# A change to a kernel

A Trainium2 kernel in raw Bass. Each change is traced through the code before it is run; then its result is given, and at the end why.

## The inputs

From the reference program:

~~~python
D_MODEL = 1024
BATCH = 1
SEQ = 512
DEPTH = 1
DEC_BATCH = 8
DEC_SEQ = 4
PAST_LEN = 1024
PAGE_SIZE = 128
EPS = 1e-6
NEG_INF = -1e30
FORCE_SCORE = 1e4
GDN_HEADS = 4
GDN_DK = 128
GDN_DV = 128
GDN_CONV = 4
GDN_CHUNK = 64
NSA_HEADS = 8
NSA_KV_HEADS = 2
NSA_HD = 64
NSA_GROUP = NSA_HEADS // NSA_KV_HEADS
CMP_BLOCK = 32
SEL_BLOCK = 64
SEL_TOPK = 16
WINDOW = 512
SEL_QBLOCK = 64
WIN_QBLOCK = 128
N_KV_STREAMS = 4
REL_BUCKETS = 32
REL_MAX_DIST = 2048
PEER_HEADS = 8
PEER_NKEYS = 128
PEER_EXPERTS = PEER_NKEYS * PEER_NKEYS
PEER_QDIM = 128
PEER_TOPK = 16
PEER_TBLOCK = 256
GDN_QK = GDN_HEADS * GDN_DK
GDN_V = GDN_HEADS * GDN_DV
GDN_CONV_CH = 2 * GDN_QK + GDN_V
NSA_Q = NSA_HEADS * NSA_HD
NSA_KV = NSA_KV_HEADS * NSA_HD
MIX_WIDTH = GDN_V + NSA_Q
OFF_CONV = 0
OFF_Z = OFF_CONV + GDN_CONV_CH
OFF_B = OFF_Z + GDN_V
OFF_A = OFF_B + GDN_HEADS
OFF_NQ = OFF_A + GDN_HEADS
OFF_NKV = OFF_NQ + NSA_Q
OFF_NWIN = OFF_NKV + N_KV_STREAMS * NSA_KV
~~~

The reference program's inputs, by name, type and shape:

~~~text
x_prompt: float32 [1, 512, 1024]
x_sample: float32 [8, 4, 1024]
cache_nsa_kv: float32 [1, 80, 128, 4, 2, 64]
page_table: int32 [8, 8]
state_win_kv: float32 [1, 8, 512, 2, 2, 64]
state_conv: float32 [1, 8, 3, 1536]
state_gdn: float32 [1, 8, 4, 128, 128]
norm1: float32 [1, 1024]
w_in: float32 [1, 1024, 3360]
gdn_conv_w: float32 [1, 4, 1536]
gdn_a_log: float32 [1, 4]
gdn_dt_bias: float32 [1, 4]
gdn_norm: float32 [1, 128]
nsa_q_norm: float32 [1, 64]
nsa_k_norm: float32 [1, 3, 64]
rel_bias: float32 [32, 8]
w_o: float32 [1, 1024, 1024]
norm2: float32 [1, 1024]
peer_wq: float32 [1, 1024, 1024]
peer_subkeys: float32 [1, 8, 2, 128, 64]
peer_u: float32 [1, 16384, 1024]
peer_v: float32 [1, 16384, 1024]
~~~

## The kernel

This version passes the check below. Parts that the changes do not touch are left out, as marked.

~~~python
from contextlib import ExitStack
import math
import numpy as np
import concourse.bass as bass
from concourse import mybir
F32 = mybir.dt.float32
BF16 = mybir.dt.bfloat16
U32 = mybir.dt.uint32
I32 = mybir.dt.int32
ALU = mybir.AluOpType
ACT = mybir.ActivationFunctionType
AX = mybir.AxisListType
P = 128
D_MODEL = 1024
KD = D_MODEL // P
SEQ = 512
DEC_BATCH = 8
DEC_SEQ = 4
NSAMP = DEC_BATCH * DEC_SEQ
TOK = SEQ + NSAMP
TILES = SEQ // P + 1
ROWS = [P] * (TILES - 1) + [NSAMP]
EPS = 1e-6
NEG = -1e30
GH = 4
CONV_CH = 1536
CT = CONV_CH // P
TAPS = 4
# ... lines 29 to 32 left out
CS = TAPS - 1 + DEC_SEQ
# ... lines 34 to 36 left out
        self.eng, self.sem, self.n = eng, sem, 0
# ... lines 38 to 43 left out
class scope:
    def __init__(self, nc, ctx, tag, side="left", light=False):
        self.nc, self.ctx, self.tag, self.sems, self.side, self.light = nc, ctx, tag, [], side, light
        ctx.callback(self.close)
    def sb(self, name, shape, dtype=F32):
        return self.ctx.enter_context(self.nc.sbuf_tensor(f"{self.tag}_{name}", shape, dtype, side=self.side))
    def ps(self, name, shape, dtype=F32):
        return self.ctx.enter_context(self.nc.psum_tensor(f"{self.tag}_{name}", shape, dtype))
    def sem(self, name):
        self.sems.append(self.nc.alloc_semaphore(f"{self.tag}_{name}"))
        return self.sems[-1]
    def close(self):
        if self.sems:
            self.nc.clear_and_free_semaphores(self.sems)
            self.nc.all_engine_barrier(sem_only=self.light)
def project_stage(nc, I, O, S):
    with ExitStack() as ctx:
# ... lines 61 to 67 stand in the diff
        sq = a.sb("sq", [P, TILES])
        ms = a.sb("ms", [P, TILES])
        rt = a.sb("rt", [P, TILES])
        rstd = a.sb("rstd", [P, TILES])
        tp = [a.ps(f"tp{i}", [P, 4, P]) for i in range(2)]
        acc = [a.ps(f"acc{i}", [P, 512]) for i in range(4)]
        accs = [a.ps(f"accs{i}", [P, 512]) for i in range(2)]
        HALF = TOK // 2
# ... lines 76 to 127 left out
        def _(dve):
            def normalise(m):
# ... lines 130 to 134 left out
                dve.reciprocal(rstd[0:r, m:m + 1], rt[0:r, m:m + 1]).then_inc(rstd_ok, 1)
                dve.wait_ge(rstd_ok, m + 1)
                if m == 0:
                    dve.wait_ge(gain_in, 16)
                dve.scalar_tensor_tensor(out=xs[0:r, m % 2, :], in0=x[0:r, m % 2, :],
                                         scalar=rstd[0:r, m:m + 1], in1=gain[0:r, :],
                                         op0=ALU.mult, op1=ALU.mult).then_inc(xs_ok, 1)
# ... lines 142 to 148 stand in the diff
                if kind == "t" and c == 0 and m + 1 < TILES:
                    normalise(m + 1)
                if kind == "t" and j % 2 == 1:
                    dve.wait_ge(mm_ok, j + 1)
                    n = min(512, COLS - c)
                    dve.tensor_copy(S.h_tok[0:ROWS[m], m, c:c + n],
                                    acc[j % 4][0:ROWS[m], 0:n]).then_inc(out_v, 1)
# ... lines 156 to 165 left out
        def _(pe):
# ... lines 167 to 179 left out
            for j, (kind, m, c) in enumerate(jobs):
# ... lines 181 to 184 left out
                if kind == "t":
                    n = min(512, COLS - c)
                    pe.wait_ge(tp_used, 2 * m + 2)
# ... lines 188 to 194 stand in the diff
                    n = c // 4
                    if c % 4 == 0:
                        pe.wait_ge(wc_in[n % 2], 16 * (n // 2 + 1))
                    if c >= 2:
# ... lines 199 to 207 stand in the diff
SAMPLE_LEVELS = int(math.log2(DEC_SEQ))
# ... lines 209 to 307 left out
        tailc_ok, tail_T, tailr_ok, stored = (a.sem(n) for n in ("tailc_ok", "tail_T", "tailr_ok", "stored"))
# ... lines 309 to 394 left out
def delta_stage(nc, I, O, S):
    NP = TILES - 1
    SM = TILES - 1
    QS = P ** -0.5
    with ExitStack() as ctx:
# ... lines 400 to 408 left out
        gl = a.sb("gl", [P, NP, GH])
# ... lines 410 to 416 stand in the diff
        bc = lambda x, r, n: x.unsqueeze(2).to_broadcast([r, GH, n])
        hb = lambda x, r, n: x.unsqueeze(1).to_broadcast([r, GH, n])
# ... lines 419 to 421 left out
        flat, at = S.conv_in[:, :, :].rearrange("p c w -> p (c w)"), DEC_BATCH * GH * P
# ... lines 423 to 425 left out
        small_in, s0_in, stored = a.sem("small_in"), a.sem("s0_in"), a.sem("stored")
        dv_chain, pl_chain, ac_chain = a.sem("dv_chain"), a.sem("pl_chain"), a.sem("ac_chain")
        (nrm_e, root_ok, gates_in, exp_ok, g_ok, gc_mm, gc_ok, egc_ok, fac_ok) = (a.sem(n) for n in (
            "nrm_e", "root_ok", "gates_in", "exp_ok", "g_ok", "gc_mm", "gc_ok", "egc_ok", "fac_ok"))
# ... lines 430 to 434 left out
        (kd_ok, ks_mm, r_ok, vn_mm, vn_sb, ds_mm, st_ok, o1_ok, o_ok, yq_ok, ss_ok) = (a.sem(n) for n in (
            "kd_ok", "ks_mm", "r_ok", "vn_mm", "vn_sb", "ds_mm", "st_ok", "o1_ok", "o_ok", "yq_ok", "ss_ok"))
        (x_ok, kdx_ok, sds_mm, sst_ok, rst_ok, zg_ok, og_ok, ogT_mm, og_out) = (a.sem(n) for n in (
            "x_ok", "kdx_ok", "sds_mm", "sst_ok", "rst_ok", "zg_ok", "og_ok", "ogT_mm", "og_out"))
        items = [(lv, m) for lv in range(1, LEVELS) for m in (range(TILES) if lv < SAMPLE_LEVELS else range(NP))]
        before = [max([i for i in range(q) if items[i][1] == items[q][1]], default=None) if q else None
                  for q in range(len(items))]
# ... lines 442 to 573 left out
        def _(act):
# ... lines 575 to 604 left out
            for n, m in enumerate(scan):
# ... lines 606 to 609 left out
                act.activation(Y[0:r, n % 2, :, :], pb[2][0:r, :, :], ACT.Copy).then_inc(vn_sb, 1)
                act.wait_ge(o_ok, n + 1)
# ... lines 612 to 617 left out
            act.activation(v["rst"][:, :, :], v["ss"][:, :, :], ACT.Sqrt).then_inc(rst_ok, 1)
# ... lines 619 to 625 stand in the diff
            pool.memset(kx[:, :, :, :], 0.0).then_inc(x_ok, 1)
# ... lines 627 to 812 left out
NH = 8
HD = 64
# ... lines 815 to 825 left out
SEQS = 2
# ... lines 827 to 835 left out
    rows = np.concatenate([np.asarray(rel), np.full((1, NH), NEG, np.float32)]).astype(np.float32)
    at = buckets()
# ... lines 838 to 841 left out
    bias_p = laid(h, d, d >= 0).reshape(P, NH * SEQ)
# ... lines 843 to 845 left out
    bias_s = laid(h, d, d >= 0)
    c = np.arange(WIN)[None, :]
    d = WIN + t - c
    return dict(bias_p=bias_p, bias_s=bias_s, bias_w=laid(h, d, d <= WIN))
def keys_stage(nc, I, O, S, scratch):
    NG = 18
    W = NG * HD
    with ExitStack() as ctx:
        a = scope(nc, ctx, "ky")
        gq, gk = a.sb("gq", [P, HD]), a.sb("gk", [P, 3, HD])
        gain = a.sb("gain", [P, NG, HD])
# ... lines 857 to 862 left out
# ... lines 863 to 869 stand in the diff
# ... lines 870 to 873 left out
# ... lines 874 to 884 stand in the diff
            sp.wait_ge(gate_out, 16 * DEC_SEQ)
            for t in range(DEC_SEQ):
# ... lines 887 to 893 stand in the diff
                sp.dma_start(O["kv_rows_prompt"][0, 0, rows].rearrange("t s g d -> t (s g d)"),
                             S.h_tok[:, m, C_KV:C_WIN]).then_inc(stored, 16)
                sp.dma_start(O["win_prompt"][0, 0, rows].rearrange("t s g d -> t (s g d)"),
                             S.h_tok[:, m, C_WIN:C_G]).then_inc(stored, 16)
            sp.wait_ge(hn_ok, TILES)
            sp.dma_start(O["kv_rows_sample"][0].rearrange("b t s g d -> (b t) (s g d)"),
                         S.h_tok[0:NSAMP, TILES - 1, C_KV:C_WIN]).then_inc(stored, 16)
# ... lines 901 to 908 stand in the diff
            dve.wait_ge(gains_in, 32)
            step(dve.memset(gain[:, :, :], 1.0))
# ... lines 911 to 916 left out
            dve.wait_ge(gex_ok, 2)
# ... lines 918 to 1028 left out
def attend_prompt_stage(nc, I, O, S, ex, m, n0, n1):
    nk, nb, nt = (m + 1) * P, 4 * (m + 1), m + 1
    at = lambda i: n0 + int((n1 - n0) * i / (NH + 2))
    with ExitStack() as ctx:
        a = scope(nc, ctx, f"a{m}", light=True)
        lg = a.sb("lg", [P, 2, 2, nk])
# ... lines 1035 to 1041 stand in the diff
        p_s = [a.ps(f"p_s{i}", [P, SEQ]) for i in range(2)]
        p_t = [a.ps(f"p_t{i}", [P, 4, P]) for i in range(2)]
# ... lines 1044 to 1046 left out
        c_mm, c_lg, c_e, c_ok, ct_mm, ct_ok, cpv_mm, c_out, o_ok, oT_mm = (a.sem(n) for n in (
# ... lines 1048 to 1055 left out
        def _(sp):
            if m == 0:
                sp.dma_start(table[:, :], I["page_table"].rearrange("b n -> (b n)").unsqueeze(0)
# ... lines 1059 to 1065 stand in the diff
        def _(pool):
# ... lines 1067 to 1071 left out
        def _(pe):
            def scores(h):
                g, j = h // PH, h % PH
                rows = slice(g * HD, (g + 1) * HD)
# ... lines 1076 to 1125 left out
        def _(dve):
            step = Chain(dve, chain)
            if m == 0:
                dve.wait_ge(table_in, 16)
                dve.wait_ge(row_ok, 1)
# ... lines 1131 to 1136 stand in the diff
            l = lc[:, :, 0:nb]
# ... lines 1138 to 1141 left out
            dve.tensor_tensor(l, l, mc[:, :].unsqueeze(2).to_broadcast([P, NH, nb]), ALU.subtract).then_inc(c_lg, 1)
# ... lines 1143 to 1151 left out
            def copy_turned(h):
# ... lines 1153 to 1156 left out
                dve.tensor_copy(pt[:, h % 2, 1, :, :], p_t[1][:, 0:nt, :]).then_inc(t_ok, 1)
# ... lines 1158 to 1161 left out
            step(dve.tensor_scalar(cf[:, 2, :], sm[:, 2, :], 1e-30, None, ALU.max))
# ... lines 1163 to 1169 stand in the diff
                    logits(i)
# ... lines 1171 to 1174 left out
            dve.wait_ge(pv_mm, NH)
            dve.wait_ge(e_ok, 2 * NH)
# ... lines 1177 to 1179 left out
            for br in range(2):
                last = dve.tensor_tensor(oc[:, br, :, :], p_o[br][:, :, :],
                                         cf[:, br, :].unsqueeze(2).to_broadcast([P, NH, HD]), ALU.mult)
# ... lines 1183 to 1189 stand in the diff
            l = lc[:, :, 0:nb]
# ... lines 1191 to 1193 left out
            act.activation(pct[:, :], p_t[0][:, 1, :], ACT.Copy).then_inc(ct_ok, 1)
            def exps(h):
                act.wait_ge(nm_ok, h + 1)
                for br in range(2):
                    act.activation(lg[:, h % 2, br, :], lg[:, h % 2, br, :], ACT.Exp,
                                   bias=nm[:, h, br:br + 1], accum_out=sm[:, br, h:h + 1]).then_inc(e_ok, 1)
            def copy_turned(h):
# ... lines 1201 to 1205 left out
                act.activation(pt[:, h % 2, 0, :, :], p_t[0][:, 0:nt, :], ACT.Copy).then_inc(t_ok, 1)
            for i in range(NH + 2):
# ... lines 1208 to 1210 left out
                if 1 <= i <= NH:
# ... lines 1212 to 1218 stand in the diff
    NQB, GROUPS_OF = SEQS, DEC_BATCH // SEQS
    R = 32 * NQB
# ... lines 1221 to 1224 left out
    at = lambda bb, i: n0 + int((n1 - n0) * (bb + i) / GROUPS_OF)
    with ExitStack() as ctx:
# ... lines 1227 to 1243 left out
        p_t = [a.ps(f"p_t{i}", [P, 4, P]) for i in range(2)]
# ... lines 1245 to 1249 left out
        s_mm, c_mm, c_lg, c_e, pn_ok, imp_mm, nm_ok, e_ok, pv_mm, o_ok = (a.sem(n) for n in (
            "s_mm", "c_mm", "c_lg", "c_e", "pn_ok", "imp_mm", "nm_ok", "e_ok", "pv_mm", "o_ok"))
# ... lines 1252 to 1276 left out
        def _(pe):
# ... lines 1278 to 1300 left out
            for bb in range(GROUPS_OF):
# ... lines 1302 to 1333 left out
                for b in range(NQB):
                    rows = slice(32 * b, 32 * b + 32)
# ... lines 1336 to 1346 left out
                pe.wait_ge(o_ok, bb + 1)
                pe.transpose(p_t[0][:, 0, 0:R], o2[:, :], S.ident[0:R, 0:R]).then_inc(a_mm, 1)
                ex.pe(pe, at(bb, 1))
# ... lines 1350 to 1355 stand in the diff
                                       S.other_seq[0:R, 0:NQB].unsqueeze(2).to_broadcast([R, NQB, DEC_SEQ]),
                                       S.bias_s[0:R, PAST:PAST + DEC_SEQ].unsqueeze(1)
# ... lines 1358 to 1423 left out
        def _(act):
            for bb in range(GROUPS_OF):
                ex.act(act, at(bb, 0.3))
                act.wait_ge(c_lg, bb + 1)
                act.activation(lc[:, :], lc[:, :], ACT.Exp, bias=nm[:, 0:1], accum_out=sm[:, 0:1]).then_inc(c_e, 1)
                ex.act(act, at(bb, 0.45))
                act.wait_ge(nm_ok, bb + 1)
                act.activation(ls[:, :], ls[:, :], ACT.Exp, bias=nm[:, 1:2], accum_out=sm[:, 1:2]).then_inc(e_ok, 1)
                act.activation(lw[:, :], lw[:, :], ACT.Exp, bias=nm[:, 2:3], accum_out=sm[:, 2:3]).then_inc(e_ok, 1)
                ua = A_USES * bb
                act.wait_ge(a_mm, ua + 1)
                act.activation(pts[:, 0:4, :], p_t[0][:, :, 0:R], ACT.Copy).then_inc(a_ok, 1)
                act.wait_ge(a_mm, ua + 2)
# ... lines 1437 to 1447 stand in the diff
            act.wait_ge(a_ok, A_USES * GROUPS_OF)
            act.sem_inc(ex.mixed, 1)
PEERS = 8
KEYS = 128
TOPK = 16
PICKS = PEERS * TOPK
FAR = -3e38
# ... lines 1455 to 1463 stand in the diff
        self.I, self.O, self.S = I, O, S
        a = scope(nc, ctx, "ex", side="right", light=True)
        self.uv = a.sb("uv", [P, SLOTS, 2 * D_MODEL])
        self.xn = a.sb("xn", [P, 2, D_MODEL])
        self.hres = a.sb("hres", [P, 2, D_MODEL])
# ... lines 1469 to 1472 left out
        self.dots, self.ge = (a.sb(n, [P, 2, BATCH]) for n in ("dots", "ge"))
# ... lines 1474 to 1480 stand in the diff
        self.dot_ok, self.ge_ok, self.w_ok, self.diag_ok, self.v_used, self.y_ok = (a.sem(n) for n in (
            "dot_ok", "ge_ok", "w_ok", "diag_ok", "v_used", "y_ok"))
# ... lines 1483 to 1490 stand in the diff
        m = min(n // P, TILES - 1)
# ... lines 1492 to 1500 left out
    def last(self, m):
# ... lines 1502 to 1569 left out
    def act(self, act, upto):
        for n in range(self.n_act, upto):
            b = n // BATCH
            if n < UNITS and n % BATCH == BATCH - 1:
                act.wait_ge(self.dot_ok, BATCH * (b + 1))
                if b >= 2:
                    act.wait_ge(self.w_ok, b - 1)
                act.activation(self.ge[:, b % 2, :], self.dots[:, b % 2, :], ACT.Gelu).then_inc(self.ge_ok, 1)
            j = n - D_LAG
            if 0 <= j < UNITS and not self.on_dve(j):
                m, k = self.tile(j)
                i = sum(not self.on_dve(i) for i in range(j))
                act.wait_ge(self.w_ok, j // BATCH + 1)
                if i == 0:
                    act.wait_ge(self.spread_ok, 1)
                if i >= D_SLOTS:
                    act.wait_ge(self.v_used, i - D_SLOTS + 1)
                r = ROWS[m]
                shape = self.S.ident[:, :] if m < TILES - 1 else self.spread[:, :]
                act.activation(self.diag[:, i % D_SLOTS, 0:r], shape, ACT.Copy,
                               scale=self.w[:, j // BATCH % 4, j % BATCH:j % BATCH + 1]).then_inc(self.diag_ok, 1)
        self.n_act = max(upto, self.n_act)
    def pe(self, pe, upto):
        for n in range(self.n_pe, upto):
            j = n - C_LAG
            if 0 <= j < UNITS and not self.on_dve(j):
                m, k = self.tile(j)
                ours = [i for i in range(self.last(m) - self.size(m), self.last(m)) if not self.on_dve(i)]
                r, s = ROWS[m], j % SLOTS
                i = sum(not self.on_dve(i) for i in range(j))
                pe.wait_ge(self.diag_ok, i + 1)
                pe.wait_ge(self.uv_in[s], 16 * (j // SLOTS + 1))
                if j == ours[0] and m >= 1:
                    pe.wait_ge(self.y_ok, m)
                for half in range(2):
                    c = D_MODEL + half * 512
                    mm = pe.matmul(self.out[0:r, half, :], self.diag[:, i % D_SLOTS, 0:r],
                                   self.uv[:, s, c:c + 512], start=(j == ours[0]), stop=(j == ours[-1]))
                mm.then_inc(self.v_used, 1)
        self.n_pe = max(upto, self.n_pe)
    def weights(self, sp, upto):
        for c in range(self.n_ring, min(upto, CHUNKS * TILES)):
            k, s = c % CHUNKS, c % W_SLOTS
            w = self.I["w_o"][0] if k < KD else self.I["peer_wq"][0]
            if c >= W_SLOTS:
                sp.wait_ge(self.ring_used, c - W_SLOTS + 1)
            sp.dma_start(self.ring[:, s, :], w[k % KD * P:(k % KD + 1) * P, :]).then_inc(self.ring_in[s], 16)
# ... lines 1617 to 1620 left out
    def store(self, sp, m):
        dst = self.O["y_prompt"][0, m * P:(m + 1) * P, :] if m < TILES - 1 else \
            self.O["y_sample"].rearrange("b t d -> (b t) d")
        sp.wait_ge(self.y_ok, m + 1)
# ... lines 1625 to 1638 stand in the diff
        n0 = n1
    return out
SHARE = shares()
def route_stage(nc, I, O, S, ex, m, n0, n1):
# ... lines 1643 to 1656 stand in the diff
        val = a.sb("val", [P, 2 * heads, TOPK])
        where = a.sb("where", [P, 2 * heads, TOPK], U32)
        wf = a.sb("wf", [P, 2, heads, TOPK])
        top = a.sb("top", [P, heads, TOPK])
        pos = a.sb("pos", [P, heads, TOPK], U32)
# ... lines 1662 to 1674 stand in the diff
        psc = [[b[c][:, :].rearrange("p (h n) -> p h n", n=KEYS) for c in range(2)] for b in (acc, pq)]
        scs = big[:, :].rearrange("p (h c n) -> p h c n", c=2, n=KEYS)
        mm_ok, h_ok, sq_ok, ms_ok, root_ok, xn_ok, tp_mm, xnT_ok = (a.sem(n) for n in (
            "mm_ok", "h_ok", "sq_ok", "ms_ok", "root_ok", "xn_ok", "tp_mm", "xnT_ok"))
        q_mm, qa_ok, qv_ok, qT_mm, qT_ok, sc_mm, sc_ok, top_ok, exp_ok = (a.sem(n) for n in (
            "q_mm", "qa_ok", "qv_ok", "qT_mm", "qT_ok", "sc_mm", "sc_ok", "top_ok", "exp_ok"))
        chain = a.sem("chain")
# ... lines 1682 to 1687 stand in the diff
            if m >= 1:
                ex.load_x(sp, m)
            ex.weights(sp, CHUNKS * (m + 1) + W_SLOTS)
            if sample:
                sp.wait_ge(sc_ok, 4)
                for i in range(QUADRANTS):
                    rows = slice(i * NSAMP, (i + 1) * NSAMP)
                    sp.dma_start(sc[rows, :, :].rearrange("p i n -> p (i n)"), big[0:r, 512 * i:512 * i + 512])\
                        .then_inc(sc_in, 16)
                for i in range(1, QUADRANTS):
                    rows = slice(i * NSAMP, (i + 1) * NSAMP)
                    sp.dma_start(ex.xn[rows, par, :], xn).then_inc(ex.spread_in, 16)
                sp.wait_ge(sc_in, 16 * QUADRANTS)
# ... lines 1701 to 1707 stand in the diff
                    for part in range(2):
# ... lines 1709 to 1730 stand in the diff
# ... lines 1731 to 1733 left out
            if m == 0:
                pe.wait_ge(ex.keys_in, 16)
            pe.wait_ge(qT_ok, 2)
            pe.wait_ge(h_ok, 1)
            for n in range(2):
                for j in range(4):
                    for c in range(2):
                        rows = slice(c * HD, (c + 1) * HD)
# ... lines 1742 to 1746 left out
        def _(dve):
            step = Chain(dve, chain)
# ... lines 1749 to 1755 stand in the diff
                c = slice(part * 512, part * 512 + 512)
                last = dve.tensor_tensor(hres[:, c], acc[part][0:r, :], hres[:, c], ALU.add)
            last.then_inc(h_ok, 1)
            dve.wait_ge(sq_ok, 1)
# ... lines 1760 to 1778 stand in the diff
                    for i in range(n):
                        last = dve.max(vals(i)[:, lo:lo + 8], src(i))
# ... lines 1781 to 1783 left out
                    for i in range(n):
                        last = dve.max_index(places(i)[:, lo:lo + 8], vals(i)[:, lo:lo + 8], src(i))
                    step(last)
                    if lo == 0:
                        ex.dve(dve, at3(1))
                        for i in range(n):
                            last = dve.match_replace(src(i), vals(i)[:, 0:8], src(i), FAR)
                        step(last)
                ex.dve(dve, at3(2))
            def picks(g, since, until):
                part = lambda f: at(since + (until - since) * f)
                gate = ex.gate[:, par, heads * TOPK * g:heads * TOPK * (g + 1)].rearrange("p (h k) -> p h k", h=heads)
                pick = ex.pick[:, par, heads * TOPK * g:heads * TOPK * (g + 1)].rearrange("p (h k) -> p h k", h=heads)
# ... lines 1797 to 1802 stand in the diff
                step(dve.tensor_tensor(cand[:, :, :, :], v[:, :, 0, :].unsqueeze(3).to_broadcast(shape),
                                       v[:, :, 1, :].unsqueeze(2).to_broadcast(shape), ALU.add))
                best(lambda h: top[:, h, :], heads, lambda h: cand[:, h, :, :].rearrange("p a b -> p (a b)"),
                     lambda h: pos[:, h, :], lambda i: part(0.4 + 0.1 * (i + 1)))
                if m >= 2 and g == 0:
                    ex.wait_used(dve, ex.last(m - 2) - 1)
                    ex.wait_used(dve, ex.last(m - 2) - 2)
                    ex.wait_used(dve, ex.last(m - 2) - 3)
                step(dve.tensor_tensor(gate, top[:, :, :], top[:, :, 0:1].to_broadcast([P, heads, TOPK]), ALU.subtract))
                dve.sem_inc(top_ok, 1)
                step(dve.tensor_scalar(half[:, 0, :, :], pos[:, :, :], 4, None, ALU.logical_shift_right))
                step(dve.tensor_scalar(half[:, 1, :, :], pos[:, :, :], TOPK - 1, None, ALU.bitwise_and))
                step(dve.tensor_copy(halff[:, :, :, :], half[:, :, :, :]))
                for c in range(2):
                    step(dve.tensor_tensor(cand[:], halff[:, c, :, :].unsqueeze(3).to_broadcast(shape),
                                           S.index16[:, :].unsqueeze(1).unsqueeze(1).to_broadcast(shape), ALU.is_equal))
                    step(dve.tensor_tensor(cand[:], cand[:], wf[:, c, :, :].unsqueeze(2).to_broadcast(shape), ALU.mult))
                    step(dve.tensor_reduce(eid[:, c, :, :], cand[:], AX.X, ALU.add))
                    ex.dve(dve, part(0.8 + 0.1 * c))
                dve.wait_ge(exp_ok, g + 1)
                step(dve.tensor_reduce(tot[:, :], gate, AX.X, ALU.add))
                step(dve.reciprocal(tot[:, :], tot[:, :]))
                step(dve.tensor_tensor(gate, gate, tot[:, :].unsqueeze(2).to_broadcast([P, heads, TOPK]), ALU.mult))
# ... lines 1826 to 1849 stand in the diff
            act.wait_ge(qT_mm, 1)
            act.activation(qT[:, 0:4, 0:r], tp[0][:, :, 0:r], ACT.Copy).then_inc(qT_ok, 1)
            act.wait_ge(qT_mm, 2)
            for n in range(2):
                act.wait_ge(sc_mm, n + 1)
# ... lines 1855 to 1861 stand in the diff
            ex.act(act, n1)
# ... lines 1863 to 1865 left out
def experts_end(nc, ex):
    with ExitStack() as ctx:
# ... lines 1868 to 1870 left out
        def _(sp):
            for m in range(TILES - 2, TILES):
# ... lines 1873 to 1878 stand in the diff
# ... lines 1879 to 1889 left out
    S.ident = a.sb("ident", [P, P])
    S.index16 = a.sb("index16", [P, TOPK])
    S.mean = a.sb("mean", [P, 2 * CB - 4])
    S.other_seq = a.sb("other_seq", [P, 4])
    S.peers = a.sb("peers", [P, P])
    S.in_group = a.sb("in_group", [P, 2])
def shared(nc, ctx, S):
    a = scope(nc, ctx, "sh")
    S.ones, S.upper, S.neg_strict, S.neg_upper = (
        a.sb(n, [P, P]) for n in "ones upper neg_strict neg_upper".split())
    S.join = a.sb("join", [P, LEVELS, P])
    S.seq_ones, S.seq_upper, S.seq_neg_strict, S.seq_neg_upper = (
        a.sb(n, [NSAMP, NSAMP]) for n in "seq_ones seq_upper seq_neg_strict seq_neg_upper".split())
    S.seq_pick = a.sb("seq_pick", [NSAMP, DEC_BATCH])
    S.mean_rep = a.sb("mean_rep", [P, TILES - 1, P])
# ... lines 1905 to 1910 stand in the diff
    S.x_in, S.gain_in = [a.sem(f"x_in{i}") for i in range(2)], a.sem("gain_in")
    S.w_tok = a.sb("w_tok", [P, KD, COLS])
    S.w_in = [a.sem(f"w_in{k}") for k in range(KD)]
def shared_delta(nc, ctx, S):
    a = scope(nc, ctx, "sg")
    S.cs = a.sb("cs", [P, CT, TOK])
    S.zs = a.sb("zs", [P, TILES, 512])
    S.nrm = a.sb("nrm", [P, TILES, 8])
def shared_attend(nc, ctx, S):
    a = scope(nc, ctx, "sa", side="right", light=True)
    region = a.sb("region", [P, NH * SEQ + PH * TOK + 2 * SEQ + (TILES - 1) * 2 * P + NH * HD])
    at = NH * SEQ
    S.bias = region[:, 0:at].rearrange("p (h k) -> p h k", h=NH)
    S.qT = region[:, at:at + PH * TOK].rearrange("p (j t) -> p j t", j=PH)
    at += PH * TOK
    S.kT = region[:, at:at + 2 * SEQ].rearrange("p (b t) -> p b t", b=2)
    at += 2 * SEQ
    S.v = region[:, at:at + (TILES - 1) * 2 * P].rearrange("p (m b d) -> p m b d", m=TILES - 1, b=2)
# ... lines 1929 to 1934 stand in the diff
    S.gates = a.sb("gates", [P, TILES, 24])
    S.gates_s = a.sb("gates_s", [SEQS * 32, DEC_BATCH // SEQS, 3])
    S.bias_s = a.sb("bias_s", [P, PAST + DEC_SEQ])
    S.bias_w = a.sb("bias_w", [P, WIN])
    S.page_row = a.sb("page_row", [P, DEC_BATCH * PAGES], U32)
# ... lines 1940 to 1946 stand in the diff
                 y_prompt, y_sample, kv_rows_prompt, win_prompt, conv_prompt, gdn_prompt,
                 kv_rows_sample, win_sample, conv_sample, gdn_sample):
    I = dict(x_prompt=x_prompt, x_sample=x_sample, cache_rows=cache_rows, win_rows=win_rows, page_table=page_table,
             state_win_kv=state_win_kv, state_conv=state_conv, state_gdn=state_gdn, norm1=norm1, w_in=w_in,
             gdn_conv_w=gdn_conv_w, gdn_a_log=gdn_a_log, gdn_dt_bias=gdn_dt_bias, gdn_norm=gdn_norm,
             nsa_q_norm=nsa_q_norm, nsa_k_norm=nsa_k_norm, bias_p=bias_p, bias_s=bias_s, bias_w=bias_w, w_o=w_o, norm2=norm2,
             peer_wq=peer_wq, peer_keysT=peer_keysT, peer_uv=peer_uv)
# ... lines 1954 to 1956 left out
    S = Shared()
# ... lines 1958 to 1973 left out
        ex = Experts(nc, whole, I, O, S)
        n0 = 0
        for stage, m, n1 in PLAN:
# ... lines 1977 to 2002 left out
    rows = _np.array(inputs['cache_nsa_kv'][0]).reshape(-1, P, 4 * P)
# ... lines 2004 to 2018 left out
~~~

## The check

Each version is built for the chip and then run in the instruction-level simulator with its race detector on. The run must end, and the outputs must be finite and agree with the reference within bounds. A version can fail by a data race, a semaphore race, a deadlock, NaN or inf, wrong values, a read of memory that it has not written, or a refusal by the build. The simulator fills memory that was never written with NaN and refuses most reads of bytes that still belong to an earlier tile.

## Change 1, to the kernel above

~~~diff
--- before.py
+++ after.py
@@ -61,7 +61,7 @@
         a = scope(nc, ctx, "pj")
         x, gain, x_in, gain_in = S.x, S.gain, S.x_in, S.gain_in
         junk = a.sb("junk", [P, D_MODEL], BF16)
-        xnT = S.mixT
+        xnT = lambda k: (S.mixG, S.mixX)[k // GH][:, k % GH, :]
         w_tok, w_in = S.w_tok, S.w_in
         w_conv = a.sb("w_conv", [P, 2, KD, 512])
         xs = a.sb("xs", [P, 2, D_MODEL])
@@ -142,7 +142,7 @@
                 for g in range(2):
                     n = 2 * m + g
                     dve.wait_ge(tp_ok, n + 1)
-                    dve.tensor_copy(xnT[:, 4 * g:4 * g + 4, m * P:m * P + r],
+                    dve.tensor_copy((S.mixG, S.mixX)[g][:, :, m * P:m * P + r],
                                     tp[n % 2][:, :, 0:r]).then_inc(tp_used, 1)
             normalise(0)
             for j, (kind, m, c) in enumerate(jobs):
@@ -188,7 +188,7 @@
                     for k in range(KD):
                         if j == 0:
                             pe.wait_ge(w_in[k], 16)
-                        mm = pe.matmul(acc[j % 4][0:ROWS[m], 0:n], xnT[:, k, m * P:m * P + ROWS[m]],
+                        mm = pe.matmul(acc[j % 4][0:ROWS[m], 0:n], xnT(k)[:, m * P:m * P + ROWS[m]],
                                        w_tok[:, k, c:c + n], start=(k == 0), stop=(k == KD - 1))
                     mm.then_inc(mm_ok, 1)
                 else:
@@ -199,9 +199,9 @@
                         pe.wait_ge(samp_out, c - 1)
                     for k in range(KD):
                         w = w_conv[:, n % 2, k, c % 4 * P:(c % 4 + 1) * P]
-                        pe.matmul(accs[j % 2][:, 0:HALF], w, xnT[:, k, HALF:TOK],
+                        pe.matmul(accs[j % 2][:, 0:HALF], w, xnT(k)[:, HALF:TOK],
                                   start=(k == 0), stop=(k == KD - 1))
-                        mm = pe.matmul(acc[j % 4][:, 0:HALF], w, xnT[:, k, 0:HALF],
+                        mm = pe.matmul(acc[j % 4][:, 0:HALF], w, xnT(k)[:, 0:HALF],
                                        start=(k == 0), stop=(k == KD - 1))
                     mm.then_inc(mm_ok, 1)
 LEVELS = int(math.log2(P))
@@ -410,7 +410,7 @@
         kn, knT, vb, aT, L, U, T = (a.sb(n, [P, TILES, GH, P]) for n in "kn knT vb aT L U T".split())
         LM = a.sb("LM", [P, 2, GH, P])
         Y = S.h_tok[:, 0:2, C_Z:C_Z + GH * P].rearrange("p x (h n) -> p x h n", h=GH)
-        spare = S.mixT[:, GH:KD, :].rearrange("p c t -> p (c t)")
+        spare = S.mixX[:, :, :].rearrange("p c t -> p (c t)")
         dm, dt_ = (spare[:, i * 1024:(i + 1) * 1024].rearrange("p (x h n) -> p x h n", x=2, h=GH) for i in range(2))
         pb = [a.ps(f"pb{i}", [P, 4, P]) for i in range(8)]
         block = ctx.enter_context(nc.Block())
@@ -619,7 +619,7 @@
             for m in range(TILES):
                 r = ROWS[m]
                 act.wait_ge(ogT_mm, m + 1)
-                act.activation(S.mixT[:, 0:GH, m * P:m * P + r], pb[m % 2][:, :, 0:r], ACT.Copy).then_inc(og_out, 1)
+                act.activation(S.mixG[:, :, m * P:m * P + r], pb[m % 2][:, :, 0:r], ACT.Copy).then_inc(og_out, 1)
         @block.gpsimd
         def _(pool):
             pool.memset(st[:, :, :], 0.0).then_inc(x_ok, 1)
@@ -863,7 +863,7 @@
         pv = a.ps("pv", [P, P])
         gains_in, gain_ok, sq_ok, ss_ok, rs_ok, root_ok, hg_ok, hn_ok = (a.sem(n) for n in (
             "gains_in", "gain_ok", "sq_ok", "ss_ok", "rs_ok", "root_ok", "hg_ok", "hn_ok"))
-        bias_in, stored, gex_ok = (a.sem(n) for n in ("bias_in", "stored", "gex_ok"))
+        gex_ok, stored = a.sem("gex_ok"), a.sem("stored")
         qT_mm, kT_mm, qT_ok, kT_ok, cmp_mm, qbd_ok, gz_ok, gate_ok, gate_out = (a.sem(n) for n in (
             "qT_mm", "kT_mm", "qT_ok", "kT_ok", "cmp_mm", "qbd_ok", "gz_ok", "gate_ok", "gate_out"))
         chain, ac_chain = a.sem("chain"), a.sem("ac_chain")
@@ -874,11 +874,11 @@
         def _(sp):
             sp.dma_start(gq[:, :], I["nsa_q_norm"].to_broadcast([P, HD])).then_inc(gains_in, 16)
             sp.dma_start(gk[:, :, :], I["nsa_k_norm"].to_broadcast([P, 3, HD])).then_inc(gains_in, 16)
-            sp.dma_start(S.bias[:, :, :].rearrange("p h k -> p (h k)"), I["bias_p"]).then_inc(bias_in, 16)
-            sp.dma_start(S.bias_s[:, :], I["bias_s"]).then_inc(bias_in, 16)
-            sp.dma_start(S.bias_w[:, :], I["bias_w"]).then_inc(bias_in, 16)
+            sp.dma_start(S.bias[:, :, :].rearrange("p h k -> p (h k)"), I["bias_p"]).then_inc(S.bias_in, 16)
+            sp.dma_start(S.bias_s[:, :], I["bias_s"]).then_inc(S.bias_in, 16)
+            sp.dma_start(S.bias_w[:, :], I["bias_w"]).then_inc(S.bias_in, 16)
             sp.dma_start(O["win_sample"][0, :, 0:WIN - DEC_SEQ], I["state_win_kv"][0, :, DEC_SEQ:WIN])\
-                .then_inc(stored, 16)
+                .then_inc(S.rows_out, 16)
             sp.wait_ge(gate_ok, 1)
             for t in range(DEC_SEQ):
                 sp.dma_start(scratch["gates"][t], S.gates[t:NSAMP:DEC_SEQ, TILES - 1, :]).then_inc(gate_out, 16)
@@ -887,7 +887,7 @@
                 for bb in range(DEC_BATCH // SEQS):
                     sp.dma_start(S.gates_s[t:32 * SEQS:DEC_SEQ, bb, :],
                                  dram(scratch["gates"], (t * DEC_BATCH + SEQS * bb) * 24, [[3, SEQS * NH], [1, 3]]))\
-                        .then_inc(bias_in, 16)
+                        .then_inc(S.gates_in, 16)
             for m in range(TILES - 1):
                 sp.wait_ge(hn_ok, m + 1)
                 rows = slice(m * P, (m + 1) * P)
@@ -901,8 +901,7 @@
             for b in range(DEC_BATCH):
                 sp.dma_start(O["win_sample"][0, b, WIN - DEC_SEQ:WIN].rearrange("t s g d -> t (s g d)"),
                              S.h_tok[b * DEC_SEQ:(b + 1) * DEC_SEQ, TILES - 1, C_WIN:C_G]).then_inc(stored, 16)
-            sp.wait_ge(stored, 16 * (2 * TILES + DEC_BATCH))
-            sp.wait_ge(bias_in, 16 * (3 + DEC_BATCH // SEQS * DEC_SEQ))
+            sp.wait_ge(stored, 16 * (2 * TILES + DEC_BATCH - 1))
         @block.vector
         def _(dve):
             step = Chain(dve, chain)
@@ -1035,7 +1034,9 @@
         pt = a.sb("pt", [P, 2, 2, nt, P])
         lc = a.sb("lc", [P, NH, NB])
         pct = a.sb("pct", [P, P])
-        oc = a.sb("oc", [P, 3, NH, HD])
+        oc = lg[:, :, :, :].rearrange("p x b k -> p (x b k)")[:, 0:2 * NH * HD].rearrange(
+            "p (b h d) -> p b h d", b=2, h=NH) if m >= 1 else a.sb("oc", [P, 2, NH, HD])[:, :, :, :]
+        occ = a.sb("occ", [P, NH, HD])
         mx, nm = a.sb("mx", [P, NH, 2]), a.sb("nm", [P, NH, 2])
         sm, cf = a.sb("sm", [P, 3, NH]), a.sb("cf", [P, 3, NH])
         mc = a.sb("mc", [P, NH])
@@ -1059,7 +1060,6 @@
                              .to_broadcast([P, DEC_BATCH * PAGES])).then_inc(table_in, 16)
                 ex.load_x(sp, 0)
                 ex.weights(sp, W_SLOTS)
-                sp.dma_start(ex.gain[:, :], I["norm2"].to_broadcast([P, D_MODEL])).then_inc(ex.gain_in, 16)
                 sp.dma_start(ex.keys[:, :, :].rearrange("p h n -> p (h n)"), I["peer_keysT"]).then_inc(ex.keys_in, 16)
                 sp.wait_ge(table_in, 16)
         @block.gpsimd
@@ -1131,6 +1131,8 @@
                 step(dve.tensor_copy(rowf[:, :], row[:, :]))
                 step(dve.tensor_scalar(S.page_row[:, :], table[:, :], float(P), rowf[:, 0:1], ALU.mult, ALU.add))
             step(dve.memset(lc[:, :, :], 0.0))
+            if m == 0:
+                dve.wait_ge(S.bias_in, 16 * 3)
             dve.wait_ge(c_mm, 1)
             sc = p_t[0][:, 0, :].rearrange("p (h n) -> p h n", h=NH)[:, :, 0:nb]
             y0 = SEQ - P - m * P + 31
@@ -1163,7 +1165,7 @@
             step(dve.reciprocal(cf[:, 2, :], cf[:, 2, :]))
             step(dve.tensor_tensor(cf[:, 2, :], cf[:, 2, :], gt[:, 0, :], ALU.mult))
             dve.wait_ge(cpv_mm, 1)
-            dve.tensor_tensor(oc[:, 2, :, :], p_t[1][:, :, :].rearrange("p a b -> p (a b)").rearrange(
+            dve.tensor_tensor(occ[:, :, :], p_t[1][:, :, :].rearrange("p a b -> p (a b)").rearrange(
                 "p (h d) -> p h d", h=NH), cf[:, 2, :].unsqueeze(2).to_broadcast([P, NH, HD]), ALU.mult).then_inc(c_out, 1)
             for i in range(NH + 2):
                 if 1 <= i < NH:
@@ -1183,7 +1185,7 @@
             step(last)
             dve.wait_ge(c_out, 1)
             step(dve.tensor_tensor(oc[:, 0, :, :], oc[:, 0, :, :], oc[:, 1, :, :], ALU.add))
-            dve.tensor_tensor(oc[:, 0, :, :], oc[:, 0, :, :], oc[:, 2, :, :], ALU.add).then_inc(o_ok, 1)
+            dve.tensor_tensor(oc[:, 0, :, :], oc[:, 0, :, :], occ[:, :, :], ALU.add).then_inc(o_ok, 1)
             ex.dve(dve, n1)
         @block.scalar
         def _(act):
@@ -1212,7 +1214,7 @@
                     copy_turned(i - 1)
                 ex.act(act, at(i + 0.8))
             act.wait_ge(oT_mm, 1)
-            act.activation(S.mixT[:, GH:KD, m * P:(m + 1) * P], p_t[0][:, :, :], ACT.Copy).then_inc(ex.mixed, 1)
+            act.activation(S.mixA[:, :, :], p_t[0][:, :, :], ACT.Copy).then_inc(ex.mixed, 1)
             ex.act(act, n1)
 def attend_sample_stage(nc, I, O, S, ex, n0, n1):
     NEW = NSAMP
@@ -1350,6 +1352,7 @@
         @block.vector
         def _(dve):
             step = Chain(dve, chain)
+            dve.wait_ge(S.gates_in, 16 * (DEC_BATCH // SEQS) * DEC_SEQ)
             step(dve.memset(nb[:, :, :, :], NEG))
             for bb in range(GROUPS_OF):
                 step(dve.tensor_tensor(nb[:, bb, NQB * bb:NQB * bb + NQB, :],
@@ -1437,11 +1440,11 @@
                 act.activation(ptw[:, :, :], p_t[0][:, :, 0:R], ACT.Copy).then_inc(a_ok, 1)
                 ex.act(act, at(bb, 0.65))
                 act.wait_ge(a_mm, ua + 3)
-                c0 = SEQ + NQB * DEC_SEQ * bb
+                c0 = NQB * DEC_SEQ * bb
                 for par in range(2):
                     rows = slice(par * HD, (par + 1) * HD)
                     src = p_t[0][rows, 0, 0:R].rearrange("p (b j q t) -> p q j b t", b=NQB, j=4, q=2, t=DEC_SEQ)
-                    last = act.activation(S.mixT[rows, GH:KD, c0:c0 + NQB * DEC_SEQ].rearrange(
+                    last = act.activation(S.mixA[rows, :, c0:c0 + NQB * DEC_SEQ].rearrange(
                         "p j (b t) -> p j b t", t=DEC_SEQ), src[:, par], ACT.Copy)
                 last.then_inc(a_ok, 1)
                 ex.act(act, at(bb, 1))
@@ -1455,9 +1458,9 @@
 BATCH = 2
 UNITS = SEQ + NSAMP
 QUADRANTS = P // NSAMP
-SLOTS, D_SLOTS = 9, 4
-W_LAG, D_LAG, C_LAG = 1, BATCH, BATCH + 1
-A_LAG, Y_LAG, AHEAD = C_LAG, C_LAG + 3, SLOTS - C_LAG - 1
+SLOTS, D_SLOTS = 11, 5
+W_LAG, D_LAG, C_LAG = 1, BATCH, BATCH + 2
+A_LAG, Y_LAG, AHEAD = C_LAG, C_LAG + 2, SLOTS - C_LAG - 1
 CHUNKS, W_SLOTS = 2 * KD, 4
 class Experts:
     def __init__(self, nc, ctx, I, O, S):
@@ -1474,7 +1477,6 @@
         self.w = a.sb("w", [P, 4, BATCH])
         self.keys = a.sb("keys", [P, PEERS, KEYS])
         self.ring = a.sb("ring", [P, W_SLOTS, D_MODEL])
-        self.gain = a.sb("gain", [P, D_MODEL])
         self.out = a.ps("out", [P, 2, 512])
         self.uv_in = [a.sem(f"uv_in{i}") for i in range(SLOTS)]
         self.ready, self.spread_in, self.spread_ok = (a.sem(n) for n in ("ready", "spread_in", "spread_ok"))
@@ -1483,8 +1485,8 @@
         self.v_added = a.sem("v_added")
         self.y_out = [a.sem(f"y_out{i}") for i in range(2)]
         self.ring_in = [a.sem(f"ring_in{i}") for i in range(W_SLOTS)]
-        self.ring_used, self.keys_in, self.gain_in, self.mixed = (a.sem(n) for n in (
-            "ring_used", "keys_in", "gain_in", "mixed"))
+        self.ring_used, self.keys_in, self.mixed = (a.sem(n) for n in (
+            "ring_used", "keys_in", "mixed"))
         self.x_in = [a.sem(f"x_in{i}") for i in range(2)]
         self.n_dve = self.n_act = self.n_pe = self.n_uv = self.n_ring = 0
     def tile(self, n):
@@ -1625,14 +1627,14 @@
         sp.dma_start(dst, self.hres[0:ROWS[m], m % 2, :]).then_inc(self.y_out[m % 2], 16)
     def stored(self, sp, m):
         sp.wait_ge(self.y_out[m % 2], 16 * (m // 2 + 1))
-PLAN = [("attend", 0, 0), ("route", 0, 24), ("attend", 1, 54), ("route", 1, 114), ("attend", 2, 160), ("route", 2, 220),
-        ("attend", 3, 280), ("route", 3, 340), ("sample", 4, 470), ("route", 4, 500)]
+PLAN = [("attend", 0, 0), ("route", 0, 20), ("attend", 1, 50), ("route", 1, 118), ("attend", 2, 164), ("route", 2, 232),
+        ("attend", 3, 290), ("route", 3, 358), ("sample", 4, 468), ("route", 4, 502)]
 def shares():
     out, n0 = [], 0
     for stage, m, n1 in PLAN + [("end", TILES, UNITS + Y_LAG)]:
         for n in range(n0, n1):
             takes, of = {"attend": (1, 2), "sample": (1, 2), "end": (1, 3)}.get(
-                stage, (2, 3) if n < n0 + 0.3 * (n1 - n0) else (0, 1))
+                stage, (2, 3) if n < n0 + 0.36 * (n1 - n0) else (0, 1))
             j = n - C_LAG
             if 0 <= j < UNITS:
                 out.append(j < SEQ and j % of < takes)
@@ -1643,14 +1645,14 @@
     r, par = ROWS[m], m % 2
     sample = m == TILES - 1
     if m == 0:
-        at = lambda share: n0 + int(max(share - 0.65, 0) / 0.35 * (n1 - n0))
+        at = lambda share: n0 + int(max(share - 0.7, 0) / 0.3 * (n1 - n0))
     else:
         at = lambda share: n0 + int(share * (n1 - n0))
     heads = 2 if sample else 4
     with ExitStack() as ctx:
         a = scope(nc, ctx, f"r{m}", light=True)
         xnT = a.sb("xnT", [P, KD, P])
-        qT = a.sb("qT", [P, PEERS, P])
+        qT = xnT
         big = a.sb("big", [P, 2 * PEERS * KEYS])
         sc = big[:, :].rearrange("p (i n) -> p i n", n=KEYS)
         q = big[0:r, 0:D_MODEL]
@@ -1662,13 +1664,16 @@
         half = a.sb("half", [P, 2, heads, TOPK], U32)
         halff = a.sb("halff", [P, 2, heads, TOPK])
         eid = a.sb("eid", [P, 2, heads, TOPK])
-        cand = a.sb("cand", [P, heads, TOPK, TOPK])
+        cand = xnT[:, 0:2 * heads, :].rearrange("p (h x) n -> p h (x n)", h=heads).rearrange(
+            "p h (a b) -> p h a b", a=TOPK)
         sq, ms, rt, rstd, tot = (a.sb(n, [P, k]) for n, k in (
             ("sq", 1), ("ms", 1), ("rt", 1), ("rstd", 1), ("tot", heads)))
         if sample:
             sc = a.sb("sc", [P, 2 * heads, KEYS])
             sc_in = a.sem("sc_in")
         hres, xn = ex.hres[0:r, par, :], ex.xn[0:r, par, :]
+        gain, row_one = big[0:1, D_MODEL:2 * D_MODEL], a.sb("row_one", [1, P])
+        gain_in, one_ok, gain_mm = a.sem("gain_in"), a.sem("one_ok"), a.sem("gain_mm")
         acc = [a.ps(f"acc{i}", [P, 512]) for i in range(2)]
         tp = [a.ps(f"tp{i}", [P, 4, P]) for i in range(2)]
         pq = [a.ps(f"pq{i}", [P, 512]) for i in range(2)]
@@ -1682,6 +1687,7 @@
         block = ctx.enter_context(nc.Block(no_gpsimd_drain=True))
         @block.sync
         def _(sp):
+            sp.dma_start(gain, I["norm2"]).then_inc(gain_in, 16)
             if m >= 2:
                 ex.store(sp, m - 2)
                 ex.stored(sp, m - 2)
@@ -1701,7 +1707,7 @@
                 sp.wait_ge(ex.spread_in, 16 * (QUADRANTS - 1))
         @block.tensor
         def _(pe):
-            def project(out, lhsT, first):
+            def project(out, lhsT, first, since, until):
                 for k in range(KD):
                     c = CHUNKS * m + first + k
                     pe.wait_ge(ex.ring_in[c % W_SLOTS], 16 * (c // W_SLOTS + 1))
@@ -1709,22 +1715,29 @@
                         mm = pe.matmul(out[part][0:r, :], lhsT(k), ex.ring[:, c % W_SLOTS, part * 512:part * 512 + 512],
                                        start=(k == 0), stop=(k == KD - 1))
                     mm.then_inc(ex.ring_used, 1)
+                    ex.pe(pe, at(since + (until - since) * (k + 1) / KD))
             pe.wait_ge(ex.mixed, m + 1)
-            project(acc, lambda k: S.mixT[:, k, m * P:m * P + r], 0)
+            project(acc, lambda k: S.mixG[:, k, m * P:m * P + r] if k < GH else S.mixA[:, k - GH, 0:r], 0, 0, 0.15)
             pe.wait_ge(ex.ring_used, CHUNKS * m + KD)
             pe.sem_inc(mm_ok, 1)
-            ex.pe(pe, at(0.05))
+            pe.wait_ge(gain_in, 16)
+            pe.wait_ge(one_ok, 1)
+            for part in range(2):
+                mm = pe.matmul(pq[part][0:r, :], row_one[:, 0:r], gain[:, part * 512:part * 512 + 512],
+                               start=True, stop=True)
+            mm.then_inc(gain_mm, 1)
+            ex.pe(pe, at(0.18))
             pe.wait_ge(xn_ok, 1)
             for g in range(2):
                 for k in range(4):
                     mm = pe.transpose(tp[g][:, k, 0:r], xn[:, (4 * g + k) * P:(4 * g + k + 1) * P], S.ident[0:r, 0:r])
                 mm.then_inc(tp_mm, 1)
-            ex.pe(pe, at(0.13))
+            ex.pe(pe, at(0.2))
             pe.wait_ge(xnT_ok, 2)
-            project(pq, lambda k: xnT[:, k, 0:r], KD)
+            project(pq, lambda k: xnT[:, k, 0:r], KD, 0.2, 0.35)
             pe.wait_ge(ex.ring_used, CHUNKS * (m + 1))
             pe.sem_inc(q_mm, 1)
-            ex.pe(pe, at(0.22))
+            ex.pe(pe, at(0.35))
             pe.wait_ge(qa_ok, 1)
             pe.wait_ge(qv_ok, 1)
             for g in range(2):
@@ -1749,7 +1762,8 @@
             if m == 0:
                 dve.tensor_reduce(ex.spread[:, :], S.ident[:, :].rearrange("p (q t) -> p t q", t=NSAMP), AX.X, ALU.add)\
                     .then_inc(ex.spread_ok, 1)
-            ex.dve(dve, at(0.05))
+            dve.memset(row_one[:, :], 1.0).then_inc(one_ok, 1)
+            ex.dve(dve, at(0.15))
             dve.wait_ge(mm_ok, 1)
             dve.wait_ge(ex.x_in[par], 16 * (m // 2 + 1))
             for part in range(2):
@@ -1760,19 +1774,21 @@
             dve.tensor_scalar(ms[0:r, :], sq[0:r, :], 1.0 / D_MODEL, EPS, ALU.mult, ALU.add).then_inc(ms_ok, 1)
             dve.wait_ge(root_ok, 1)
             step(dve.reciprocal(rstd[0:r, :], rt[0:r, :]))
-            if m == 0:
-                dve.wait_ge(ex.gain_in, 16)
-            dve.scalar_tensor_tensor(out=xn, in0=hres, scalar=rstd[0:r, 0:1], in1=ex.gain[0:r, :],
-                                     op0=ALU.mult, op1=ALU.mult).then_inc(xn_ok, 1)
-            ex.dve(dve, at(0.13))
+            dve.wait_ge(gain_mm, 1)
+            for part in range(2):
+                c = slice(part * 512, part * 512 + 512)
+                last = dve.scalar_tensor_tensor(out=xn[:, c], in0=hres[:, c], scalar=rstd[0:r, 0:1],
+                                                in1=pq[part][0:r, :], op0=ALU.mult, op1=ALU.mult)
+            last.then_inc(xn_ok, 1)
+            ex.dve(dve, at(0.18))
             dve.wait_ge(tp_mm, 2)
             dve.tensor_copy(xnT[:, 4:8, 0:r], tp[1][:, :, 0:r]).then_inc(xnT_ok, 1)
-            ex.dve(dve, at(0.22))
+            ex.dve(dve, at(0.35))
             dve.wait_ge(q_mm, 1)
             dve.tensor_copy(q[:, 512:1024], pq[1][0:r, :]).then_inc(qv_ok, 1)
             dve.wait_ge(qT_mm, 2)
             dve.tensor_copy(qT[:, 4:8, 0:r], tp[1][:, :, 0:r]).then_inc(qT_ok, 1)
-            ex.dve(dve, at(0.3))
+            ex.dve(dve, at(0.4))
             shape = [P, heads, TOPK, TOPK]
             def best(vals, n, src, places, at3):
                 for lo in (0, 8):
@@ -1797,6 +1813,7 @@
                 best(lambda i: val[:, i, :], 2 * heads, lambda i: sc[:, 2 * heads * g + i, :], lambda i: where[:, i, :],
                      lambda i: part(0.13 * (i + 1)))
                 f = where[:, :, :].rearrange("p (h c) k -> p h c k", c=2)
+                dve.wait_ge(sc_ok, 4)
                 dve.tensor_scalar(wf[:, 0, :, :], f[:, :, 0, :], float(KEYS), None, ALU.mult)
                 dve.tensor_copy(wf[:, 1, :, :], f[:, :, 1, :])
                 v = val[:, :, :].rearrange("p (h c) k -> p h c k", c=2)
@@ -1826,24 +1843,24 @@
                 dve.tensor_tensor(pick, eid[:, 0, :, :], eid[:, 1, :, :], ALU.add).then_inc(ex.ready, 1)
             if sample:
                 dve.wait_ge(sc_in, 16 * QUADRANTS)
-                picks(0, 0.3, 1)
+                picks(0, 0.4, 1)
             else:
                 dve.wait_ge(sc_ok, 2)
-                picks(0, 0.3, 0.65)
+                picks(0, 0.4, 0.7)
                 dve.wait_ge(sc_ok, 4)
-                picks(1, 0.65, 1)
+                picks(1, 0.7, 1)
             ex.dve(dve, n1)
         @block.scalar
         def _(act):
-            ex.act(act, at(0.05))
+            ex.act(act, at(0.15))
             act.wait_ge(h_ok, 1)
             act.activation(big[0:r, 0:D_MODEL], hres, ACT.Square, accum_out=sq[0:r, :]).then_inc(sq_ok, 1)
             act.wait_ge(ms_ok, 1)
             act.activation(rt[0:r, :], ms[0:r, :], ACT.Sqrt).then_inc(root_ok, 1)
-            ex.act(act, at(0.13))
+            ex.act(act, at(0.18))
             act.wait_ge(tp_mm, 1)
             act.activation(xnT[:, 0:4, 0:r], tp[0][:, :, 0:r], ACT.Copy).then_inc(xnT_ok, 1)
-            ex.act(act, at(0.22))
+            ex.act(act, at(0.35))
             act.wait_ge(q_mm, 1)
             act.wait_ge(sq_ok, 1)
             act.activation(q[:, 0:512], pq[0][0:r, :], ACT.Copy).then_inc(qa_ok, 1)
@@ -1855,7 +1872,7 @@
                 for c in range(2):
                     act.activation(scs[0:r, 4 * n:4 * n + 4, c, :], psc[n][c][0:r, :, :], ACT.Copy).then_inc(sc_ok, 1)
             for g in range(1 if sample else 2):
-                ex.act(act, at(0.82 if sample else (0.56, 0.92)[g]))
+                ex.act(act, at(0.85 if sample else (0.62, 0.92)[g]))
                 act.wait_ge(top_ok, g + 1)
                 gate = ex.gate[:, par, heads * TOPK * g:heads * TOPK * (g + 1)]
                 act.activation(gate, gate, ACT.Exp).then_inc(exp_ok, 1)
@@ -1873,6 +1890,7 @@
                 ex.store(sp, m)
             for m in range(TILES - 2, TILES):
                 ex.stored(sp, m)
+            sp.wait_ge(ex.S.rows_out, 16)
         @block.gpsimd
         def _(pool):
             ex.pool(pool, end)
@@ -1905,6 +1923,7 @@
     S.head_rows = a.sb("head_rows", [P, 8])
     S.h_tok = a.sb("h_tok", [P, TILES, COLS])
     S.conv_in = a.sb("conv_in", [P, CT, CW])
+    S.mixX = a.sb("mixX", [P, KD - GH, TOK])
 def shared_weights(nc, ctx, S):
     a = scope(nc, ctx, "sw")
     S.x, S.gain = a.sb("x", [P, 2, D_MODEL]), a.sb("gain", [P, D_MODEL])
@@ -1929,6 +1948,7 @@
     at += (TILES - 1) * 2 * P
     S.vbd = region[:, at:at + NH * HD].rearrange("p (h d) -> p h d", h=NH)
     S.region = region
+    S.bias_in, S.gates_in, S.rows_out = a.sem("bias_in"), a.sem("gates_in"), a.sem("rows_out")
     S.kT_new, S.v_new = a.sb("kT_new", [P, 2, NSAMP]), a.sb("v_new", [NSAMP, 2, P])
     S.kcT = a.sb("kcT", [P, GROUPS, NB])
     S.qbd = a.sb("qbd", [P, DEC_BATCH, GROUPS, PH, DEC_SEQ])
@@ -1940,7 +1960,8 @@
 def scratch_tensors(nc):
     return {"gates": nc.dram_tensor("scratch_gates", [DEC_SEQ, DEC_BATCH, 24], F32, kind="Internal").ap()}
 def mix(nc, ctx, S):
-    S.mixT = scope(nc, ctx, "mx").sb("mixT", [P, KD, TOK])
+    a = scope(nc, ctx, "mx")
+    S.mixG, S.mixA = a.sb("mixG", [P, GH, TOK]), a.sb("mixA", [P, KD - GH, P])
 def decoder_step(nc, x_prompt, x_sample, cache_rows, win_rows, page_table, state_win_kv, state_conv, state_gdn,
                  norm1, w_in, gdn_conv_w, gdn_a_log, gdn_dt_bias, gdn_norm, nsa_q_norm, nsa_k_norm,
                  bias_p, bias_s, bias_w, w_o, norm2, peer_wq, peer_keysT, peer_uv,
~~~

### Trace

1. The hunks in order.
- Project, delta: `xnT` becomes `S.mixG` for chunks 0-3 and `S.mixX` for 4-7; `spare` moves to `mixX`.
- Keys: bias DMAs count on `S.bias_in`, gate rows on `S.gates_in`, the window copy on `S.rows_out`. The closing waits shrink.
- Attend: `oc` aliases `lg` for m >= 1, `occ` is new, output goes to `mixA`, and DVE waits on `bias_in`.
- Sample: a `gates_in` wait, and `mixA` columns from 0.
- Experts: SLOTS 11, D_SLOTS 5, C_LAG 4, Y_LAG 6, AHEAD 6; `gain` is gone; new PLAN.
- Route: `qT = xnT`, `cand` in `xnT`, norm2 broadcast by PE into `pq`, new expert boundaries, and a `sc_ok` wait.
- End: a `rows_out` wait. Shared: `mixX`, three semaphores, `mixG`, `mixA`.

2. Split of `mixT`. For k=0, 3, 4, 7 the lambda gives G[0], G[3], X[0], X[3]. DVE writes g=0 into all four planes of G and g=1 into X, so each plane is written under the name that is read. `spare` holds 4*544 = 2176 floats and two views take 2048. In delta, ACT writes `mixG` with tile columns up to 544, and the route reads `m*P:m*P+r`, ending at 544.

3. `mixA` has one tile. Could attend m+1 overwrite it while route m reads? The PE does `pe.wait_ge(ex.ring_used, CHUNKS * m + KD)` after the chunks that read it, so its matmuls have completed before the PE leaves route m, and the stage barrier follows. In the sample stage c0 = 0, 8, 16, 24 with 8 columns each, so 32 columns are filled, and route 4 reads `0:r` = 32. `act.wait_ge(a_ok, ...)` precedes `mixed`.

4. Keys counts. `stored` has 8 prompt stores, 1 sample store and 8 window stores, 17 in all; the wait is 2*5+8-1 = 17. `gates_in` takes 4*4 DMAs = 256, which matches the wait. `bias_in` takes 3 DMAs and the wait asks for 48, the full total, so a partial mix cannot pass. It sits before the prompt logits on DVE, and DVE is the engine whose printed line reads `S.bias_s` later. `rows_out` is awaited in the end stage. The lines that open and close the `sa` scope are left out. It is on the right side like `ex`, and nothing printed closes it before the end.

5. `oc` on `lg`. For m=1 the size is 2*2*256 = 1024 floats and `oc` needs 2*8*64 = 1024; m=3 has 2048. Does somebody still read `lg`? Before the writes stand `dve.wait_ge(pv_mm, NH)` and `dve.wait_ge(e_ok, 2 * NH)`. The last PV product follows all transposes on the PE, whose matmuls complete in order, and `e_ok` covers ACT's exponentials. For m=0, `lg` has 512 floats and a separate tensor is made. `occ` is written with `c_out`, and the wait remains before the add.

6. The norm2 gain. SP loads `big[0:1, 1024:2048]`. ACT's Square writes only `big[0:r, 0:1024]`, so the bytes are disjoint. The PE waits for `gain_in` 16 and `one_ok` 1, then multiplies [1,r] by [1,512] per bank: K=1, both operands at partition 0, 512 fp32 in one bank, start=True. The Trainium skill's PSUM page allows exactly one bank. DVE waits `gain_mm`, and `scalar_tensor_tensor` has one PSUM input, within that page's limit of one. The next PE write to `pq` comes after `xn_ok` and `xnT_ok`, later than both DVE reads. ACT later writes scores over the gain bytes after `sc_mm`, behind the PE read.
Can the early DMA hit an attend operand? The last DVE add is awaited by the PE through `o_ok`, and the PE by ACT through `oT_mm`, before the barrier.

7. `qT = xnT`. The PE reads `xnT` in the q projection, waits `ring_used` 16(m+1), then increments `q_mm`. ACT writes planes 0-3 after `qT_mm` 1 and DVE planes 4-7 after `qT_mm` 2, both past that wait.

8. `cand` in `xnT`. For heads=4, 8 planes of 128 = 4*256; for heads=2, 4 planes = 2*256; x and n merge contiguously. The score matmuls read `qT`, so a write at picks(0) is dangerous if only `sc_ok` 2 is known. The new `dve.wait_ge(sc_ok, 4)` precedes the first cand write and implies `sc_mm` 2. In the printed ACT loop the four copies run without a DVE wait. The PE lines after the score matmuls are left out.

9. Rings. Pool reaches unit n+6 in slot (n+6)%11, whose old owner is n-5, consumed at lag 4 in step n-1. `diag`: ACT's unit j is at n=j+2; the one five earlier is at most j-5, done by PE at j-1 = n-3. `w` has four batches: batch b is written after `ge_ok` b+1, and ACT queued its older diags before that. DVE's own read of unit 2b-7 is at 2b-3, before 2b+2.

10. Tile handover. Last unit of tile 0 is 127, Y at 127+6 = 133. Unit 128 is at step 132 in attend 2, where 128%2 = 0 goes to DVE; PE's first is 129 at step 133. With C_LAG 3 the PE step came earlier against the same Y step, so slack grew. Tile 4: unit 512 at step 516, Y at 517, both inside the single end call. The exact PE and DVE boundaries inside attend are partly left out.

11. PLAN. Route 1 ends at 118, route 2 at 232, route 3 at 358, route 4 at 502; adding AHEAD 6 gives 124, 238, 364, 508, below 128, 256, 384, 512. Route 2 starts at 164, past 134, so `ex.store(sp, 0)` finds `y_ok`; routes 3 and 4 start at 290 and 468 against 262 and 390.

12. Could the new route boundaries form a cycle? PE reaches at(0.15) inside the projection, and ACT and DVE go there unconditionally. `gain_mm` is issued before `ex.pe(at(0.18))`, so DVE passes it and advances to 0.18. DVE's 0.35 needs expert products the PE gives inside its second projection, whose ring is fed by SP. Picks 0: top at part(0.7) = 0.61, ACT at 0.62, DVE then 0.67 before `exp_ok`. Picks 1: 0.91, 0.92, 0.97. Sample: 0.82, 0.85, 0.94. ACT's level always covers DVE's before `top_ok`, and DVE passes ACT's before `exp_ok`. (Correction: picks 0's 0.8 mark is 0.64, which also exceeds 0.62.) For m=0, `at` is 0 up to share 0.7, and `ready` for the first picks has come by then.

13. Space. In routes 0 to 3: +16384 slots +512 diag +512 row_one, against -4096 gain, -4096 qT, -4096 cand, -6656 mix, a fall of about 1.5 KiB. Attend 3: +16896 -4096 -6656 -4096 = +2048. Sample: about +6 KiB. The full totals cannot be formed from the printed lines.

14. Weighing. No fault is established. The riskiest new access is `cand` over `qT`, closed by `dve.wait_ge(sc_ok, 4)`; next is `oc` over `lg`, closed by `pv_mm` and `e_ok`. What remains is space in the sample stage and a boundary cycle in unseen lines. The forecast is a pass.

Verdict before the run: it passes the check (chance of passing: 77 in 100).

### Result

The version passed the check. It also gave the right result on a Trainium2 chip.

## Why change 1 passed

A near version failed with a data race:

~~~text
RaceCondition: Single-core race (core 0)
WRITE(ex_keys) without proper synchronization with prior op READ(sh_h_tok) that updates sa_rows_out to 160, but this WRITE only waited on sa_rows_out >= 0 since its last clear or decrement (49 increments before that are not counted). Both are SDMA packets (numbered per (queue, engine) ring, over the whole run, in the order their producers registered them): prior is packets on HWDGE queue of SP (qSPDynamicHW) engines 0,1,2,3,4,5,6,7,8,9,10,11,12,13,14,15 (#61 on engine 0); current is packets on HWDGE queue of SP (qSPDynamicHW) engines 0,1,2,3,4,5,6,7,8,9,10,11,12,13,14,15 (#76 on engine 0): the [cut]
[cut]
~~~

From that version to this one:

~~~diff
--- before.py
+++ after.py
@@ -864,5 +864,5 @@
         gains_in, gain_ok, sq_ok, ss_ok, rs_ok, root_ok, hg_ok, hn_ok = (a.sem(n) for n in (
             "gains_in", "gain_ok", "sq_ok", "ss_ok", "rs_ok", "root_ok", "hg_ok", "hn_ok"))
-        gex_ok, stored = a.sem("gex_ok"), S.rows_out
+        gex_ok, stored = a.sem("gex_ok"), a.sem("stored")
         qT_mm, kT_mm, qT_ok, kT_ok, cmp_mm, qbd_ok, gz_ok, gate_ok, gate_out = (a.sem(n) for n in (
             "qT_mm", "kT_mm", "qT_ok", "kT_ok", "cmp_mm", "qbd_ok", "gz_ok", "gate_ok", "gate_out"))
@@ -879,5 +879,5 @@
             sp.dma_start(S.bias_w[:, :], I["bias_w"]).then_inc(S.bias_in, 16)
             sp.dma_start(O["win_sample"][0, :, 0:WIN - DEC_SEQ], I["state_win_kv"][0, :, DEC_SEQ:WIN])\
-                .then_inc(stored, 16)
+                .then_inc(S.rows_out, 16)
             sp.wait_ge(gate_ok, 1)
             for t in range(DEC_SEQ):
@@ -902,4 +902,5 @@
                 sp.dma_start(O["win_sample"][0, b, WIN - DEC_SEQ:WIN].rearrange("t s g d -> t (s g d)"),
                              S.h_tok[b * DEC_SEQ:(b + 1) * DEC_SEQ, TILES - 1, C_WIN:C_G]).then_inc(stored, 16)
+            sp.wait_ge(stored, 16 * (2 * TILES + DEC_BATCH - 1))
         @block.vector
         def _(dve):
@@ -1890,5 +1891,5 @@
             for m in range(TILES - 2, TILES):
                 ex.stored(sp, m)
-            sp.wait_ge(ex.S.rows_out, 16 * (2 * TILES + DEC_BATCH))
+            sp.wait_ge(ex.S.rows_out, 16)
         @block.gpsimd
         def _(pool):
~~~

The weak place is the end of the keys stage. Seventeen stores read `S.h_tok` there: eight prompt, one sample, eight window-tail. After `S.h_tok` is released, attend 0 loads `ex.keys`; the message shows that this write reaches bytes those stores read. `sp.wait_ge(stored, 16 * (2 * TILES + DEC_BATCH - 1))`, with `stored` a semaphore of its own, asks for 16 * 17 = 272, every increment, before SP leaves the stage. Only the `state_win_kv` copy moves to `S.rows_out` and is awaited in `experts_end`. It is DRAM to DRAM, touches no SBUF, and its rows `0:WIN - DEC_SEQ` are disjoint from the tail rows.

The near version put all eighteen DMAs on `S.rows_out` and waited only at the end. The message names a WRITE of `ex_keys` against a READ of `sh_h_tok` that takes `sa_rows_out` to 160, while the write had waited for 0. 160 is the tenth DMA in code order, likely the `kv_rows_sample` store. Both ran on SP's queue.

The deciding rule is from the skill page on DMA: between different ones of the 16 engines the same queue does not order two DMAs; the full completion count does. The message agrees.

The trace in hindsight. The forecast was right. Step 4 decided it: it counted 8 + 1 + 8 = 17 and matched 2*5+8-1, but did not say that these stores read `S.h_tok`, whose bytes are reused by `ex.keys`; step 14 ranked `cand` over `qT` as the riskiest access instead. Steps 3 to 6, 9, 10 and 12 lean partly on left-out lines: the scope openings, attend's PE code, Pool's ring code and DVE's expert code. Step 13 could not total the space. The result settles the two doubts of step 14, sample-stage space and a boundary cycle: the version built, ended and was right on the chip.

To carry over. When a stage's closing DMA wait is moved or its semaphore is shared with a later stage, sort the DMAs by the bytes they touch: those that touch no SBUF or DRAM bytes that are reused before the later wait may be awaited there, and for the others keep a wait before the reuse.
